# A change to a kernel

A Trainium2 kernel in Tile. Each change is traced through the code before it is run; then its result is given, and at the end why.

## The inputs

From the reference program:

~~~python
D_MODEL = 1024
BATCH = 1
SEQ = 512
DEPTH = 1
D_CONV = D_MODEL // 2
CONV_W = 3
D_RWKV = D_MODEL // 2
HEAD_SIZE = 64
N_HEADS = D_RWKV // HEAD_SIZE
DECAY_LORA = 64
ICLR_LORA = 64
GATE_LORA = 128
GN_EPS = 64e-5
D_FF = 2816
RMS_EPS = 1e-6
COLS_A = 3 * D_CONV
COLS_B = 3 * D_RWKV + DECAY_LORA + ICLR_LORA + GATE_LORA
COLS_G = 2 * D_MODEL
COLS_IN = COLS_A + COLS_B + COLS_G
SPLIT_B = [D_RWKV, 2 * D_RWKV, 3 * D_RWKV, 3 * D_RWKV + DECAY_LORA, 3 * D_RWKV + DECAY_LORA + ICLR_LORA]
kernel_name = "hybrid_shortconv_rwkv7_macaron"
_first_inputs = setup_inputs
_narrow_inputs = setup_inputs
~~~

The reference program's inputs, by name, type and shape:

~~~text
x: float32 [1, 512, 1024]
ffn1_norm: float32 [1, 1024]
ffn1_w_gate: float32 [1, 1024, 2816]
ffn1_w_up: float32 [1, 1024, 2816]
ffn1_w_down: float32 [1, 2816, 1024]
mix_norm: float32 [1, 1024]
w_in: float32 [1, 1024, 5376]
conv_w: float32 [1, 3, 512]
w_out_a: float32 [1, 512, 1024]
mu_b: float32 [1, 1792]
w0: float32 [1, 512]
w_decay_up: float32 [1, 64, 512]
a0: float32 [1, 512]
w_iclr_up: float32 [1, 64, 512]
w_gate_up: float32 [1, 128, 512]
k_k: float32 [1, 512]
k_a: float32 [1, 512]
r_k: float32 [1, 8, 64]
ln_x_w: float32 [1, 512]
ln_x_b: float32 [1, 512]
w_out_b: float32 [1, 512, 1024]
w_o: float32 [1, 1024, 1024]
ffn2_norm: float32 [1, 1024]
ffn2_w_gate: float32 [1, 1024, 2816]
ffn2_w_up: float32 [1, 1024, 2816]
ffn2_w_down: float32 [1, 2816, 1024]
final_norm: float32 [1024]
~~~

## The kernel

This version passes the check below. Parts that the changes do not touch are left out, as marked.

~~~python
import heapq
import re
from contextlib import ExitStack
import numpy as np
import concourse.bass as bass
import concourse.tile as tile
from concourse import mybir
from concourse._compat import with_exitstack
F32 = mybir.dt.float32
F32R = mybir.dt.float32r
AF = mybir.ActivationFunctionType
ALU = mybir.AluOpType
P = 128
S = 512
D = 1024
KT = D // P
DFF = 2816
FT = DFF // P
HS = 64
NP = 4
NH = 8
NQ = S // P
CH = 64
NC = S // CH
RMS_EPS = 1e-6
GN_EPS = 64e-5
DECAY_C = 0.6065306597126334
DOWN_SPLIT = ((0, 8), (8, 16), (16, 22))
FFN2_TAIL = 3
VEC = {}
# ... lines 31 to 33 left out
    VEC[_n] = _o
    _o += _c
NVEC = _o
CST = {"ident": 0, "blk": 128, "strict": 256, "incl": 384, "off": 512, "scan": 640}
NCST = 640 + S
class Part:
    def __init__(self, tile_, steps=(), arr=None, key=None):
        self.tile, self.steps, self.key = tile_, steps, key
        self.arr = np.zeros(tile_.shape, np.int8) if arr is None else arr
    def __getitem__(self, k):
        return Part(self.tile, self.steps + (lambda ap: ap[k],), self.arr[k], self.key)
    def keyed(self, key):
        return Part(self.tile, self.steps, self.arr, key)
    def bitcast(self, dt):
        return Part(self.tile, self.steps + (lambda ap: ap.bitcast(dt),), self.arr, self.key)
    def unsqueeze(self, d):
        return Part(self.tile, self.steps + (lambda ap: ap.unsqueeze(d),), np.expand_dims(self.arr, d), self.key)
    def broadcast_to(self, shape):
        return Part(self.tile, self.steps + (lambda ap: ap.broadcast_to(shape),), np.broadcast_to(self.arr, shape), self.key)
    def rearrange(self, pat, **ax):
        left, right = [[g.strip("()").split() for g in re.findall(r"\([^)]*\)|\S+", side)] for side in pat.split("->")]
        dims = {}
        for g, n in zip(left, self.arr.shape):
            known = int(np.prod([ax.get(d, 1) for d in g]))
            for d in g:
                dims[d] = ax.get(d, n // known)
        flat = [d for g in left for d in g]
        a = self.arr.reshape([dims[d] for d in flat]).transpose([flat.index(d) for g in right for d in g])
        a = a.reshape([int(np.prod([dims[d] for d in g])) for g in right])
        return Part(self.tile, self.steps + (lambda ap: ap.rearrange(pat, **ax),), a, self.key)
    @property
    def free(self):
        return int(np.prod(self.arr.shape[1:]))
    def real(self):
        ap = self.tile.real()
        for f in self.steps:
            ap = f(ap)
        return ap
class Slot:
    def __init__(self, pool, shape, dt, tag, name):
        self.pool, self.shape, self.dt, self.tag, self.name = pool, tuple(shape), dt, tag, name
        self.users, self.state, self.made = [], {}, None
        self.psum = tag == "ps"
    def real(self):
        if self.made is None:
            self.made = self.pool.tile(list(self.shape), self.dt, tag=f"{self.tag}{self.place}" if self.tag else self.name, name=self.name)
        return self.made
TABLES = {AF.Silu: "silu", AF.Sigmoid: "sigmoid", AF.Tanh: "sigmoid", AF.Exp: "exp", AF.Sqrt: "sqrt"}
class Op:
    __slots__ = ("i", "ways", "deps", "outs", "left", "ready", "slots", "frees", "table", "end", "eng", "start")
class Plan:
    LOAD = 1300.0
    SPARE = {"t2k": ((100, 2), (300, 4), (800, 8))}
    def spare(self, tag, ahead):
        return max([n for d, n in self.SPARE.get(tag, ()) if ahead > d], default=0)
    @staticmethod
    def lag(a, b):
        if a == b == "PE":
            return 0.0
        return 250.0 if b == "PE" else 200.0 if a == "PE" else 130.0
    def __init__(self, tc, caps):
        self.tc, self.caps, self.ops = tc, caps, []
        nc = tc.nc
        self.engines = {"PE": nc.tensor, "DVE": nc.vector, "ACT": nc.scalar, "POOL": nc.gpsimd, "SP": nc.sync}
    @staticmethod
    def cost(eng, method, kw, out, parts):
        n = max([out.free] + [p.free for p in parts]) if eng != "PE" else out.free
        if eng == "PE":
# ... lines 102 to 107 left out
        if eng == "DVE":
            if method == "reciprocal":
                return 70 + 6.25 * n
            if method == "tensor_scalar" or (method == "tensor_copy" and not parts[0].tile.psum):
                return 70 + n / 1.92
            if method == "memset":
                return 10 + n / 1.92
            return (130 if isinstance(kw.get("scalar"), Part) else 70) + n / 0.96
        if eng == "POOL":
            if method == "memset":
                return 40 + n / 1.2
            return 150 + n / 0.475
        return 60.0
    def add(self, ways, out, parts, extra=(), table=None):
        op = Op()
        op.i, op.ways, op.table, op.outs, op.slots, op.frees = len(self.ops), ways, table, [], [], []
        deps = set()
        for p in parts:
            if isinstance(p.tile, Slot):
                for k, (w, rd) in p.tile.state.items():
                    if w is not None and (k is None or p.key is None or k == p.key):
                        deps.add(w)
        for p in [out] + list(extra):
            for k, (w, rd) in p.tile.state.items():
                if k is None or p.key is None or k == p.key:
                    if w is not None:
                        deps.add(w)
                    deps.update(rd)
        for p in parts:
            p.tile.state.setdefault(p.key, [None, set()])[1].add(op.i)
        for p in [out] + list(extra):
            if p.key is None:
                p.tile.state = {None: [op.i, set()]}
            else:
                p.tile.state[p.key] = [op.i, set()]
        for p in parts + [out] + list(extra):
            if not p.tile.users or p.tile.users[-1] != op.i:
                p.tile.users.append(op.i)
                if len(p.tile.users) == 1:
                    op.slots.append(p.tile)
                op.outs.append(p.tile)
        deps.discard(op.i)
        op.deps = deps
        self.ops.append(op)
        return op
    def order(self):
        ops, n = self.ops, len(self.ops)
        succ = [[] for _ in ops]
        for o in ops:
            o.left, o.ready, o.eng = len(o.deps), 0.0, None
            for d in o.deps:
                succ[d].append(o.i)
        tiles = {id(t): t for o in ops for t in o.outs}.values()
        live = {}
# ... lines 162 to 165 left out
        for tag, c in self.caps.items():
            if tag in live and live[tag].max() > c:
                at = int(live[tag].argmax())
                raise ValueError(f"{tag}: {live[tag].max()} live of {c}")
        places = {t: list(range(c)) for t, c in self.caps.items()}
        names = list(self.engines)
        heaps = {e: [] for e in names}
        later, parked = [], {t: {e: [] for e in names} for t in self.caps}
        free_at = {e: 0.0 for e in names}
        table, dma, dge = None, 0.0, 0.0
        front, now, done = 0, 0.0, 0
        out = []
        def enqueue(o):
            for e in o.ways:
                heapq.heappush(heaps[e], o.i)
        def fits(o):
            for t in o.slots:
                if t.tag in self.caps:
                    if not places[t.tag]:
                        return t.tag
                    same = sum(u.tag == t.tag for u in o.slots)
                    if o.i > front and live[t.tag][front:o.i].max() + same + self.spare(t.tag, o.i - front) > self.caps[t.tag]:
                        return t.tag
            return None
        def unpark(tag):
            for h in parked[tag].values():
                while h and ops[h[0]].eng is not None:
                    heapq.heappop(h)
                if h:
                    enqueue(ops[heapq.heappop(h)])
        freed = []
        for o in ops:
            if not o.left:
                enqueue(o)
        while done < n:
# ... lines 201 to 208 left out
            for e in names:
# ... lines 210 to 221 left out
                else:
                    continue
                o.eng, o.start = e, now
                c, emit, size = o.ways[e]
                if e == "ACT" and o.table is not None and o.table != table:
                    table = o.table
                    c += self.LOAD
                free_at[e] = now + c
                o.end = now + c
                if size:
                    dge = max(dge, now + 100) + 450
                    dma = max(dma, dge + 700) + size / 360.0
                    o.end = dma + 900
                for t in o.slots:
                    if t.tag in self.caps:
                        t.place = places[t.tag].pop(0)
                        if o.i > front:
                            live[t.tag][front:o.i] += 1
                out.append(o)
                done += 1
                moved = front
                while front < n and ops[front].eng is not None:
                    front += 1
                for tag in parked if front > moved else sorted({t.tag for t in o.slots if t.tag in parked}):
                    unpark(tag)
                for i in succ[o.i]:
                    s = ops[i]
                    s.left -= 1
                    lag = self.lag(e, next(iter(s.ways)))
                    s.ready = max(s.ready, o.end + lag)
                    if not s.left:
                        heapq.heappush(later, (s.ready, i))
                for t in o.outs:
                    t.left -= 1
                    if not t.left and t.tag in self.caps:
                        heapq.heappush(freed, (o.end + 200.0, t.users[0], t.name, t))
            if any(heaps[e] and free_at[e] <= now for e in names):
                continue
# ... lines 260 to 268 left out
    def issue(self):
        last = {}
        for o in self.order():
            ins = o.ways[o.eng][1]().ins
            if o.eng in last:
                self.tc.add_manual_dep(ins, last[o.eng], mybir.DependencyInfo(mybir.DependencyClass.NoSync, mybir.DependencyReason.DATA),
                                       reason="plan")
            last[o.eng] = ins.name
def real(v):
    return v.real() if isinstance(v, Part) else v
class Recorder:
    OUT = ("out", "ap")
    def __init__(self, plan, *names):
        self.plan, self.names = plan, names
# ... lines 283 to 295 left out
                m = {"copy": "copy" if e == "ACT" else "tensor_copy"}.get(method, method)
# ... lines 297 to 299 left out
                def emit(e=e, m=m):
                    k = {a: real(v) for a, v in kw.items()}
                    if m == "memset":
                        return getattr(self.plan.engines[e], m)(k["out"], k["constant"])
                    return getattr(self.plan.engines[e], m)(**k)
# ... lines 305 to 312 left out
def layer_kernel(ctx: ExitStack, tc: tile.TileContext, xT, vecs, cst, gu1, dn1, win, wout, wo, gu2, dn2, lora, gateup, gfin, out):
    nc = tc.nc
    plan = Plan(tc, {"t2k": 77, "raw": 3, "whi": 3, "wlo": 3, "inv": 2, "ps": 8})
    V, A, G, T, Q = (Recorder(plan, e) for e in ("DVE", "ACT", "POOL", "PE", "SP"))
    VG = Recorder(plan, "DVE", "POOL")
    AV = Recorder(plan, "ACT", "DVE")
    const = ctx.enter_context(tc.tile_pool(name="const", bufs=1))
    wp = ctx.enter_context(tc.tile_pool(name="wp", bufs=1))
    big = ctx.enter_context(tc.tile_pool(name="big", bufs=1))
    inv = ctx.enter_context(tc.tile_pool(name="inv", bufs=1))
    dram = ctx.enter_context(tc.tile_pool(name="dram", bufs=1, space=bass.MemoryType.DRAM))
    psp = ctx.enter_context(tc.tile_pool(name="psp", bufs=1, space=bass.MemoryType.PSUM))
    def t2k(name, shape=None, dt=F32):
        return Part(Slot(big, shape or [P, S], dt, "t2k", name))
    def wide(name):
        return Part(Slot(big, [P, S + 8], F32, "t2k", name))
    def psum(name="ps", shape=None):
        return Part(Slot(psp, shape or [P, S], F32, "ps", name))
    def fixed(name, shape, dt=F32):
        return Part(Slot(const, shape, dt, None, name))
    cs = fixed("cs", [P, NCST])
    vec = fixed("vec", [P, NVEC])
    eps_r = fixed("eps_r", [P, 1])
    lamc = fixed("lamc", [P, NP, NC])
    eps_g = fixed("eps_g", [P, 1])
    oka = fixed("oka", [P, NP])
    omu = fixed("omu", [P, 14])
    one = fixed("one", [P, P])
    ones_r = fixed("ones_r", [P, P], F32R)
    blk_r = fixed("blk_r", [P, P], F32R)
    ident = cs[:, CST["ident"]:CST["ident"] + P]
    blk = cs[:, CST["blk"]:CST["blk"] + P]
    scanm = cs[:, CST["scan"]:CST["scan"] + S]
    def mask4(which):
        m = cs[:, CST[which]:CST[which] + P]
        return m.unsqueeze(1).broadcast_to([P, NQ, P])
    def col(name, i):
        return vec[:, VEC[name] + i:VEC[name] + i + 1]
    Q.dma_start(out=vec, in_=vecs)
    V.memset(eps_r, RMS_EPS)
    V.memset(eps_g, GN_EPS)
    V.tensor_scalar(out=omu, in0=vec[:, VEC["mu_b"]:VEC["mu_b"] + 14], scalar1=-1.0, scalar2=1.0, op0=ALU.mult, op1=ALU.add)
    G.memset(one, 1.0)
    V.tensor_copy(out=ones_r, in_=one)
    V.tensor_scalar(out=oka, in0=vec[:, VEC["k_a"]:VEC["k_a"] + NP], scalar1=-1.0, scalar2=1.0, op0=ALU.mult, op1=ALU.add)
    stream = []
    for ft in range(FT):
# ... lines 360 to 384 left out
    made = []
# ... lines 386 to 401 left out
    def weights(ahead=2):
        i = pos[0]
        pos[0] += 1
        make(i + 1 + ahead)
        w = made[i]
        made[i] = None
        return w
    def mm3(ps, w, x, wsl, xsl, start, stop):
        whi, wlo = (t.keyed(wsl.start // (2 * P)) for t in w)
        xhi, xlo = x
        T.matmul(ps, lhsT=whi[:, wsl], rhs=xhi[:, xsl], start=start, stop=False)
        T.matmul(ps, lhsT=whi[:, wsl], rhs=xlo[:, xsl], start=False, stop=False)
        T.matmul(ps, lhsT=wlo[:, wsl], rhs=xhi[:, xsl], start=False, stop=stop)
    ALL = slice(0, S)
    def sl(i):
        return slice(i * P, (i + 1) * P)
    def scaled(x_t, gcol):
        hi = t2k("xhi", dt=F32R)
        lo = t2k("xlo", dt=F32R)
        A.activation(out=hi, in_=x_t, func=AF.Identity, scale=gcol)
        V.scalar_tensor_tensor(out=lo, in0=x_t, scalar=gcol, in1=hi.bitcast(F32), op0=ALU.mult, op1=ALU.subtract)
        return hi, lo
    def squares(x_t, acc, first):
        if first:
            A.activation(out=acc, in_=x_t, func=AF.Square)
        else:
            sq = t2k("sq")
            A.activation(out=sq, in_=x_t, func=AF.Square)
            G.tensor_tensor(out=acc, in0=acc, in1=sq, op=ALU.add)
    def split(t):
        hi = t2k("hi", dt=F32R)
        lo = t2k("lo", dt=F32R)
        AV.copy(out=hi, in_=t)
        VG.tensor_tensor(out=lo, in0=t, in1=hi.bitcast(F32), op=ALU.subtract)
        return hi, lo
    def total(mat, t):
        hi, lo = split(t)
        ps = psum("ps_sum")
        T.matmul(ps, lhsT=mat, rhs=hi, start=True, stop=False)
        T.matmul(ps, lhsT=mat, rhs=lo, start=False, stop=True)
        return ps
    def norm_rstd(acc):
        ps = total(ones_r, acc)
        rt = t2k("root")
        A.activation(out=rt, in_=ps, func=AF.Sqrt, scale=1.0 / D, bias=eps_r)
        rs = t2k("rstd")
        V.reciprocal(out=rs, in_=rt)
        return rs
# ... lines 450 to 483 left out
    V.tensor_scalar(out=half, in0=rs, scalar1=0.5, scalar2=None, op0=ALU.mult)
    Q.dma_start(out=cs, in_=cst)
    V.tensor_copy(out=blk_r, in_=blk)
# ... lines 487 to 490 left out
        ps = psum("ps_dn")
# ... lines 492 to 496 left out
        V.tensor_tensor(out=x1, in0=ps, in1=half, op=ALU.mult)
        V.tensor_tensor(out=x1, in0=x1, in1=xs[dt], op=ALU.add)
# ... lines 499 to 507 left out
    def project():
        w = weights()
        ps = psum("ps_in")
        for kt in range(KT):
            mm3(ps, w, xg[kt], sl(kt), ALL, kt == 0, kt == KT - 1)
        return ps
    def shifted(i, name):
        ps = project()
        pb = wide("pb")
        V.memset(pb[:, 0:1], 0.0)
        V.tensor_tensor(out=pb[:, 1:S + 1], in0=ps, in1=rs, op=ALU.mult)
        o = t2k(name)
        A.activation(out=o, in_=pb[:, 1:S + 1], func=AF.Identity, scale=omu[:, i:i + 1])
        V.scalar_tensor_tensor(out=o, in0=pb[:, 0:S], scalar=col("mu_b", i), in1=o, op0=ALU.mult, op1=ALU.add)
        return o
    def ch3(t):
        return t.rearrange("p (c t) -> p c t", t=CH)
    ld = shifted(12, "ld")
    A.activation(out=ld[0:HS], in_=ld[0:HS], func=AF.Tanh)
    sig_w, iclr = [], []
    for p in range(NP):
        ps = psum("ps_lw")
        T.matmul(ps, lhsT=lw[0:HS, sl(p)], rhs=ld[0:HS], start=True, stop=True)
        s_ = t2k("sigw")
        A.activation(out=s_, in_=ps, func=AF.Sigmoid, bias=col("w0", p))
        sig_w.append(s_)
        ps = psum("ps_la")
        T.matmul(ps, lhsT=lw[HS:P, sl(p)], rhs=ld[HS:P], start=True, stop=True)
        s_ = t2k("iclr")
        A.activation(out=s_, in_=ps, func=AF.Sigmoid, bias=col("a0", p))
        iclr.append(s_)
    lam, ilam = [], []
    for p in range(NP):
        c_ = t2k("cum")
        V.tensor_tensor_scan(out=c_, data0=scanm, data1=sig_w[p], initial=0.0, op0=ALU.mult, op1=ALU.add)
        l_ = wide("lam").rearrange("p (c t) -> p c t", t=CH + 1)
        V.memset(l_[:, :, 0:1], 1.0)
        A.activation(out=l_[:, :, 1:CH + 1], in_=ch3(c_), func=AF.Exp, scale=-DECAY_C)
        V.tensor_copy(out=lamc[:, p], in_=l_[:, :, CH])
        lam.append(l_)
        i_ = t2k("ilam")
        A.activation(out=i_, in_=c_, func=AF.Exp, scale=DECAY_C)
        ilam.append(i_)
    at, bh, kh, rt_, bf = [], [], [], [], []
    for p in range(NP):
        k_ = shifted(4 + p, "k")
        kk = t2k("kk")
        A.activation(out=kk, in_=k_, func=AF.Identity, scale=col("k_k", p))
        sq = t2k("sq")
        A.activation(out=sq, in_=k_, func=AF.Square, scale=col("k_k", p))
        ps = total(blk_r, sq)
        rt = t2k("root")
        A.activation(out=rt, in_=ps, func=AF.Sqrt)
        V.tensor_scalar(out=rt, in0=rt, scalar1=1e-12, scalar2=None, op0=ALU.max)
        V.reciprocal(out=rt, in_=rt)
        V.tensor_tensor(out=kk, in0=kk, in1=rt, op=ALU.mult)
        a_ = t2k("at")
        V.scalar_tensor_tensor(out=ch3(a_), in0=lam[p][:, :, 0:CH], scalar=-1.0, in1=ch3(kk), op0=ALU.mult, op1=ALU.mult)
        at.append(a_)
        b_ = t2k("bh")
        G.tensor_tensor(out=b_, in0=iclr[p], in1=ilam[p], op=ALU.mult)
        V.tensor_tensor(out=b_, in0=b_, in1=kk, op=ALU.mult)
        bh.append(b_)
        A.activation(out=iclr[p], in_=iclr[p], func=AF.Identity, scale=col("k_a", p), bias=oka[:, p:p + 1])
        G.tensor_tensor(out=k_, in0=k_, in1=iclr[p], op=ALU.mult)
        h_ = t2k("kh")
        G.tensor_tensor(out=h_, in0=k_, in1=ilam[p], op=ALU.mult)
        kh.append(h_)
        bf.append(k_)
    def tri(lhs, rhs, e):
        ps = psum("ps_t")
        kr = slice(HS * e, HS * e + HS)
        for q in range(NQ):
            T.matmul(ps[:, sl(q)], lhsT=lhs[kr, sl(q)], rhs=rhs[kr, sl(q)], start=True, stop=True)
        return ps.rearrange("p (q t) -> p q t", t=P)
    dg = Part(Slot(inv, [P, NH * NQ, 32], F32, "inv", "dg"))
    noff = []
    for h in range(NH):
        ps = tri(bh[h // 2], at[h // 2], h % 2)
        for b in range(4):
            A.copy(out=dg[32 * b:32 * b + 32, NQ * h:NQ * h + NQ, :], in_=ps[32 * b:32 * b + 32, :, 32 * b:32 * b + 32])
        n_ = t2k("noff", [P, NQ, P])
        V.tensor_tensor(out=n_, in0=ps, in1=mask4("off"), op=ALU.mult)
        noff.append(n_)
    ln = Part(Slot(inv, [P, 32, 32], F32, "inv", "ln"))
    V.transpose(out=ln.rearrange("p i j -> p (i j)"), in_=dg.rearrange("p s t -> p t s"))
    wi = Part(Slot(inv, [P, 32, 32], F32, "inv", "wi"))
    G.memset(wi, 0.0)
    G.memset(wi.rearrange("p i j -> p (i j)")[:, 0:1024:33], 1.0)
    for m in range(31):
        n = 31 - m
        tmp = t2k("tmp", [P, 256])
        tv = tmp[:, 0:n * (m + 1)].rearrange("p (i j) -> p i j", j=m + 1)
        V.tensor_tensor(out=tv, in0=ln[:, m + 1:32, m:m + 1].broadcast_to([P, n, m + 1]),
                        in1=wi[:, m:m + 1, 0:m + 1].broadcast_to([P, n, m + 1]), op=ALU.mult)
        V.tensor_tensor(out=wi[:, m + 1:32, 0:m + 1], in0=wi[:, m + 1:32, 0:m + 1], in1=tv, op=ALU.add)
    uo = Part(Slot(inv, [P, 32, 32], F32, "inv", "uo"))
    V.transpose(out=uo.rearrange("p i s -> p (i s)"), in_=wi.rearrange("p i j -> p (i j)"))
    ubd = []
    for h in range(NH):
        u_ = t2k("ubd", [P, NQ, P])
        G.memset(u_, 0.0)
        for b in range(4):
            r_ = slice(32 * b, 32 * b + 32)
            A.copy(out=u_[r_, :, r_], in_=uo[r_, :, NQ * h:NQ * h + NQ].rearrange("p t q -> p q t"))
        ubd.append(u_)
    for p in range(NP):
        r_ = shifted(p, "r")
        V.scalar_tensor_tensor(out=bf[p], in0=r_, scalar=col("r_k", p), in1=bf[p], op0=ALU.mult, op1=ALU.mult)
        G.tensor_tensor(out=ch3(r_), in0=ch3(r_), in1=lam[p][:, :, 1:CH + 1], op=ALU.mult)
        rt_.append(r_)
    vc, bon = [], []
    for p in range(NP):
        v_ = shifted(8 + p, "v")
        ps = total(blk_r, v_)
        c_ = t2k("vc")
        V.scalar_tensor_tensor(out=c_, in0=ps, scalar=-1.0 / HS, in1=v_, op0=ALU.mult, op1=ALU.add)
        vc.append(c_)
        ps = total(blk_r, bf[p])
        V.tensor_tensor(out=v_, in0=ps, in1=v_, op=ALU.mult)
        bon.append(v_)
    def flip(src, name):
        ps = psum("ps_x")
        for q in range(NQ):
            T.transpose(out=ps[:, sl(q)], in_=src[:, sl(q)], identity=ident)
        return ps.rearrange("p (q c) -> p q c", c=P)
    ys = []
    si, fm, em = [None] * NH, [None] * NH, [None] * NH
    for p in range(NP):
        pa = flip(at[p], "at")
        rhs = [t2k("rhs", [P, NQ, P]) for _ in range(2)]
        for e in range(2):
            A.copy(out=rhs[e][:, :, HS * e:HS * e + HS], in_=pa[:, :, HS * e:HS * e + HS])
        tok = []
        for src in (vc[p], bh[p], kh[p]):
            t_ = t2k("tok", [P, NQ, P])
            A.copy(out=t_, in_=flip(src, "tok"))
            tok.append(t_)
        v_t, b_t, k_t = tok
        pk = psum("ps_tv").rearrange("p (e q v) -> p e q v", e=2, q=NQ)
        for e in range(2):
            ps = tri(kh[p], at[p], e)
            n_ = t2k("tak", [P, NQ, P])
            V.tensor_tensor(out=n_, in0=ps, in1=mask4("strict"), op=ALU.mult)
            for q in range(NQ):
                T.matmul(pk[:, e, q, :], lhsT=n_[:, q, :], rhs=v_t[:, q, HS * e:HS * e + HS], start=True, stop=True)
        for e in range(2):
            A.copy(out=rhs[e][:, :, HS * (1 - e):HS * (1 - e) + HS], in_=pk[:, e])
        for e in range(2):
            h = 2 * p + e
            kr = slice(HS * e, HS * e + HS)
            vr = slice(HS * (1 - e), HS * (1 - e) + HS)
            pq = psum("ps_pq").rearrange("p (q x) -> p q x", x=P)
            for q in range(NQ):
                T.matmul(pq[:, q, :], lhsT=ubd[h][:, q, :], rhs=rhs[e][:, q, :], start=q == 0, stop=False, skip_group_check=True)
            p0 = t2k("pq0", [P, NQ, P])
            A.copy(out=p0, in_=pq)
            pz = psum("ps_z").rearrange("p (q x) -> p q x", x=P)
            for q in range(NQ):
                T.matmul(pz[:, q, :], lhsT=noff[h][:, q, :], rhs=p0[:, q, :], start=True, stop=True)
            z_ = t2k("z", [P, NQ, P])
            V.tensor_copy(out=z_, in_=pz)
            for q in range(NQ):
                T.matmul(pq[:, q, :], lhsT=ubd[h][:, q, :], rhs=z_[:, q, :], start=False, stop=True, skip_group_check=True)
            pf = t2k("pq", [P, NQ, P])
            A.copy(out=pf, in_=pq)
            tr = []
            for src in (bh[p], kh[p]):
                ps = tri(src, rt_[p], e)
                n_ = t2k("tr", [P, NQ, P])
                V.tensor_tensor(out=n_, in0=ps, in1=mask4("incl"), op=ALU.mult)
                tr.append(n_)
            ps = psum("ps_f")
            for q in range(NQ):
                T.matmul(ps[:, sl(q)], lhsT=pf[:, q, :], rhs=tr[0][:, q, :], start=q == 0, stop=False, skip_group_check=True)
                T.matmul(ps[vr, sl(q)], lhsT=v_t[:, q, kr], rhs=tr[1][:, q, :], start=False, stop=True, skip_group_check=True)
            f_ = t2k("fm")
            V.tensor_tensor(out=f_[kr], in0=ps[kr], in1=rt_[p][kr], op=ALU.add)
            A.copy(out=f_[vr], in_=ps[vr])
            fm[h] = f_
            e_ = t2k("em", [P, NC, HS])
            ev = e_.rearrange("p (q c) k -> p c q k", c=2)
            pe = [psum("ps_e") for _ in range(2)]
            for q in range(NQ):
                for c in range(2):
                    cr = slice(CH * c, CH * c + CH)
                    o_ = slice(q * HS, q * HS + HS)
                    T.matmul(pe[c][:, o_], lhsT=pf[cr, q, :], rhs=b_t[cr, q, kr], start=q == 0, stop=False, skip_group_check=True)
                    T.matmul(pe[c][vr, o_], lhsT=v_t[cr, q, kr], rhs=k_t[cr, q, kr], start=False, stop=True,
                                    skip_group_check=True)
            for c in range(2):
                pv = pe[c][:, 0:NQ * HS].rearrange("p (q k) -> p q k", k=HS)
                V.tensor_tensor(out=ev[kr, c], in0=pv[kr], in1=ident[kr, kr].unsqueeze(1).broadcast_to([HS, NQ, HS]), op=ALU.add)
                A.copy(out=ev[vr, c], in_=pv[vr])
            em[h] = e_
            s_ = t2k("si", [P, NC, HS])
            G.memset(s_[kr, 0:1, :], 0.0)
            G.tensor_copy(out=s_[vr], in_=ident[vr, vr].unsqueeze(1).broadcast_to([HS, NC, HS]))
            si[h] = s_
        for c in range(NC - 1):
            for e in range(2):
                h = 2 * p + e
                kr = slice(HS * e, HS * e + HS)
                ps = psum("ps_s")
                T.matmul(ps[kr, 0:HS], lhsT=em[h][:, c, :], rhs=si[h][:, c, :].keyed(c), start=True, stop=True)
                A.activation(out=si[h][kr, c + 1, :].keyed(c + 1), in_=ps[kr, 0:HS], func=AF.Copy, scale=lamc[kr, p, c:c + 1])
        if p == 0:
            lg = shifted(13, "lg")
            A.activation(out=lg, in_=lg, func=AF.Sigmoid)
        ps = psum("ps_y")
        for e in range(2):
            h = 2 * p + e
            kr = slice(HS * e, HS * e + HS)
            for c in range(NC):
                T.matmul(ps[kr, c * CH:c * CH + CH], lhsT=si[h][:, c, :].keyed(c), rhs=fm[h][:, c * CH:c * CH + CH], start=True, stop=True)
        sq = t2k("sq")
        A.activation(out=sq, in_=ps, func=AF.Square)
        y_ = t2k("y")
        V.tensor_copy(out=y_, in_=ps)
        pv = total(blk_r, sq)
        rt = t2k("root")
        A.activation(out=rt, in_=pv, func=AF.Sqrt, scale=1.0 / HS, bias=eps_g)
        V.reciprocal(out=rt, in_=rt)
        V.tensor_tensor(out=y_, in0=y_, in1=rt, op=ALU.mult)
        A.activation(out=y_, in_=y_, func=AF.Identity, scale=col("ln_x_w", p), bias=col("ln_x_b", p))
        V.tensor_tensor(out=y_, in0=y_, in1=bon[p], op=ALU.add)
        ps = psum("ps_g")
        T.matmul(ps, lhsT=gw[:, sl(p)], rhs=lg, start=True, stop=True)
        V.tensor_tensor(out=y_, in0=y_, in1=ps, op=ALU.mult)
        ys.append(split(y_))
    rs2 = t2k("rs2")
    V.tensor_tensor(out=rs2, in0=rs, in1=rs, op=ALU.mult)
# ... lines 740 to 762 left out
    def gate(name):
        ps = project()
        g_ = t2k(name)
        V.tensor_tensor(out=g_, in0=ps, in1=rs, op=ALU.mult)
        A.activation(out=g_, in_=g_, func=AF.Sigmoid)
        return g_
# ... lines 769 to 787 left out
        ps = psum("ps_ob")
# ... lines 789 to 791 left out
        V.tensor_tensor(out=m_, in0=ps, in1=mb[dt], op=ALU.mult)
        V.tensor_tensor(out=m_, in0=m_, in1=ma[dt], op=ALU.add)
        hi = t2k("mhi", dt=F32R)
        lo = t2k("mlo", dt=F32R)
        A.copy(out=hi, in_=m_)
        V.tensor_tensor(out=lo, in0=m_, in1=hi.bitcast(F32), op=ALU.subtract)
# ... lines 798 to 803 left out
        ps = psum("ps_wo")
# ... lines 805 to 808 left out
        V.tensor_tensor(out=x2, in0=ps, in1=x2, op=ALU.add)
# ... lines 810 to 812 left out
    for hf in range(2):
# ... lines 814 to 817 left out
    ps = psum("ps_rc")
# ... lines 819 to 821 left out
    A.activation(out=hc, in_=ps[:, 0:NQ], func=AF.Sqrt, scale=1.0 / D, bias=eps_r)
    V.reciprocal(out=hc, in_=hc)
    V.tensor_scalar(out=hc, in0=hc, scalar1=0.5, scalar2=None, op0=ALU.mult)
# ... lines 825 to 827 left out
        for hf in range(2):
# ... lines 829 to 835 left out
    def down(ft, q, w, halves):
        hhi, hlo = hs[ft]
        whi, wlo = w
        for lh, r, k in ((hhi, whi, 0), (hhi, wlo, 1), (hlo, whi, 2)):
            for hf in halves:
                T.matmul(accs[q][hf], lhsT=lh[:, sl(q)], rhs=r[:, hf * S:(hf + 1) * S],
                         start=ft == 0 and k == 0, stop=ft == FT - 1 and k == 2)
# ... lines 843 to 850 left out
        for hf in range(2):
# ... lines 852 to 860 left out
        V.tensor_tensor(out=ss[:, 0:1], in0=ss[:, 0:1], in1=ss[:, 1:2], op=ALU.add)
        A.activation(out=ss[:, 0:1], in_=ss[:, 0:1], func=AF.Sqrt, scale=1.0 / D, bias=eps_r)
        V.reciprocal(out=ss[:, 0:1], in_=ss[:, 0:1])
        A.activation(out=og[0], in_=og[0], func=AF.Copy, scale=ss[:, 0:1])
        V.tensor_scalar(out=og[1], in0=og[1], scalar1=ss[:, 0:1], scalar2=None, op0=ALU.mult)
        for hf in range(2):
            Q.dma_start(out=out[q * P:(q + 1) * P, hf * S:(hf + 1) * S], in_=og[hf])
    plan.issue()
def _layout(np, inp):
    f = {k: np.asarray(v) for k, v in inp.items()}
    w = {k: v[0] for k, v in f.items() if k not in ("x", "final_norm")}
    o = {}
    o["xT"] = f["x"][0].T.reshape(KT, P, S)
    def cols(v):
        return v.reshape(-1, P).T
# ... lines 876 to 878 left out
    i = np.arange(P)
    row, cl = i[:, None], i[None, :]
    same = row // CH == cl // CH
    blocks = [row == cl, same, same & (row < cl), same & (row <= cl), same & (row // 32 < cl // 32),
              np.broadcast_to((np.arange(S) % CH != 0)[None, :], (P, S))]
    o["cst"] = np.concatenate([np.broadcast_to(b, (P, b.shape[1])) for b in blocks], axis=1).astype(np.float32)
    def gu(g, u):
        s = np.stack([g, u])
        return s.reshape(2, KT, P, FT, P).transpose(3, 2, 0, 1, 4).reshape(FT, P, 2 * D)
# ... lines 888 to 899 left out
_INS = ["xT", "vecs", "cst", "gu1", "dn1", "win", "wout", "wo", "gu2", "dn2", "lora", "gateup", "gfin"]
def kernel(**inputs):
# ... lines 902 to 907 left out
    for name in _INS:
        a = lay[name]
        arrays[f"in_{name}_dram"] = a
        args.append(nc.dram_tensor(f"in_{name}_dram", a.shape, mybir.dt.from_np(a.dtype), kind="ExternalInput").ap())
    args.append(nc.dram_tensor("out_0_dram", (S, D), F32, kind="ExternalOutput").ap())
# ... lines 913 to 918 left out
~~~

## The check

Each version is built for the chip and then run in the instruction-level simulator with its race detector on. The run must end, and the outputs must be finite and agree with the reference within bounds. A version can fail by a data race, a semaphore race, a deadlock, NaN or inf, wrong values, a read of memory that it has not written, or a refusal by the build. The simulator fills memory that was never written with NaN and refuses most reads of bytes that still belong to an earlier tile. Tile gives a tile its slot at its first write; tiles of one tag take their slots in the order in which the code first writes them, while other ready work may be reordered; a deadlock over slots is found when the kernel is built. The race detector takes semaphore waits and drains, with what follows from them, as order. Queue order serves between TensorE's matmuls and transposes, except in the row-tile case below; on another engine it does not order a compute instruction's write after an earlier compute instruction's read, whatever the distance. It also counts as data races, when nothing orders them, two engines on one PSUM bank and 32-partition quadrant, reads included; two matmuls from different row tiles of one tiling mode into one bank and quadrant; and two Pool instructions in which different Q7 cores both read or both write the same 16 partitions, the cores being counted from each operand's start partition. A wait on an engine's compute instruction covers its earlier compute instructions. Most reads of SBUF or PSUM bytes last written under another tensor's name are refused, padding included.

## Change 1, to the kernel above

~~~diff
--- before.py
+++ after.py
@@ -34,8 +34,9 @@
     VEC[_n] = _o
     _o += _c
 NVEC = _o
-CST = {"ident": 0, "blk": 128, "strict": 256, "incl": 384, "off": 512, "scan": 640}
-NCST = 640 + S
+CST = {"ident": 0, "blk": 128, "strict": 256, "incl": 320, "scan": 384}
+NCST = 384 + S
+HC = NC // 2
 class Part:
     def __init__(self, tile_, steps=(), arr=None, key=None):
         self.tile, self.steps, self.key = tile_, steps, key
@@ -343,9 +344,9 @@
     ident = cs[:, CST["ident"]:CST["ident"] + P]
     blk = cs[:, CST["blk"]:CST["blk"] + P]
     scanm = cs[:, CST["scan"]:CST["scan"] + S]
-    def mask4(which):
-        m = cs[:, CST[which]:CST[which] + P]
-        return m.unsqueeze(1).broadcast_to([P, NQ, P])
+    def mask4(which, rows):
+        m = cs[rows, CST[which]:CST[which] + CH]
+        return m.unsqueeze(1).broadcast_to([m.arr.shape[0], HC, CH])
     def col(name, i):
         return vec[:, VEC[name] + i:VEC[name] + i + 1]
     Q.dma_start(out=vec, in_=vecs)
@@ -548,7 +549,9 @@
         i_ = t2k("ilam")
         A.activation(out=i_, in_=c_, func=AF.Exp, scale=DECAY_C)
         ilam.append(i_)
-    at, bh, kh, rt_, bf = [], [], [], [], []
+    ar, bk, bf = [], [], []
+    def ch4(t, hf):
+        return t.rearrange("p (c t) -> p c t", t=CH)[:, HC * hf:HC * hf + HC, :]
     for p in range(NP):
         k_ = shifted(4 + p, "k")
         kk = t2k("kk")
@@ -561,34 +564,37 @@
         V.tensor_scalar(out=rt, in0=rt, scalar1=1e-12, scalar2=None, op0=ALU.max)
         V.reciprocal(out=rt, in_=rt)
         V.tensor_tensor(out=kk, in0=kk, in1=rt, op=ALU.mult)
-        a_ = t2k("at")
-        V.scalar_tensor_tensor(out=ch3(a_), in0=lam[p][:, :, 0:CH], scalar=-1.0, in1=ch3(kk), op0=ALU.mult, op1=ALU.mult)
-        at.append(a_)
+        ar.append([t2k("ar", [P, 2, HC, CH]) for _ in range(2)])
+        bk.append([t2k("bk", [P, HC, 2, CH]) for _ in range(2)])
         b_ = t2k("bh")
         G.tensor_tensor(out=b_, in0=iclr[p], in1=ilam[p], op=ALU.mult)
-        V.tensor_tensor(out=b_, in0=b_, in1=kk, op=ALU.mult)
-        bh.append(b_)
+        for hf in range(2):
+            V.scalar_tensor_tensor(out=ar[p][hf][:, 0].keyed("a"), in0=lam[p][:, HC * hf:HC * hf + HC, 0:CH], scalar=-1.0,
+                                   in1=ch4(kk, hf), op0=ALU.mult, op1=ALU.mult)
+            V.tensor_tensor(out=bk[p][hf][:, :, 0].keyed("b"), in0=ch4(b_, hf), in1=ch4(kk, hf), op=ALU.mult)
         A.activation(out=iclr[p], in_=iclr[p], func=AF.Identity, scale=col("k_a", p), bias=oka[:, p:p + 1])
         G.tensor_tensor(out=k_, in0=k_, in1=iclr[p], op=ALU.mult)
-        h_ = t2k("kh")
-        G.tensor_tensor(out=h_, in0=k_, in1=ilam[p], op=ALU.mult)
-        kh.append(h_)
+        for hf in range(2):
+            G.tensor_tensor(out=bk[p][hf][:, :, 1].keyed("k"), in0=ch4(k_, hf), in1=ch4(ilam[p], hf), op=ALU.mult)
         bf.append(k_)
-    def tri(lhs, rhs, e):
-        ps = psum("ps_t")
-        kr = slice(HS * e, HS * e + HS)
-        for q in range(NQ):
-            T.matmul(ps[:, sl(q)], lhsT=lhs[kr, sl(q)], rhs=rhs[kr, sl(q)], start=True, stop=True)
-        return ps.rearrange("p (q t) -> p q t", t=P)
     dg = Part(Slot(inv, [P, NH * NQ, 32], F32, "inv", "dg"))
     noff = []
     for h in range(NH):
-        ps = tri(bh[h // 2], at[h // 2], h % 2)
+        p, e = h // 2, h % 2
+        kr = slice(HS * e, HS * e + HS)
+        ps = psum("ps_t")[:, 0:NQ * CH].rearrange("p (q t) -> p q t", t=CH)
+        for c in range(NC):
+            hf, j = c // HC, c % HC
+            T.matmul(ps[CH * (c % 2):CH * (c % 2) + CH, c // 2, :], lhsT=bk[p][hf][kr, j, 0].keyed("b"),
+                     rhs=ar[p][hf][kr, 0, j].keyed("a"), start=True, stop=True)
         for b in range(4):
-            A.copy(out=dg[32 * b:32 * b + 32, NQ * h:NQ * h + NQ, :], in_=ps[32 * b:32 * b + 32, :, 32 * b:32 * b + 32])
-        n_ = t2k("noff", [P, NQ, P])
-        V.tensor_tensor(out=n_, in0=ps, in1=mask4("off"), op=ALU.mult)
-        noff.append(n_)
+            A.copy(out=dg[32 * b:32 * b + 32, NQ * h:NQ * h + NQ, :], in_=ps[32 * b:32 * b + 32, :, 32 * (b % 2):32 * (b % 2) + 32])
+        if e == 0:
+            n_ = t2k("noff", [P, 2, NQ, CH])
+            G.memset(n_, 0.0)
+            noff.append(n_)
+        for c in range(2):
+            A.copy(out=n_[CH * c:CH * c + 32, e, :, 32 * c:32 * c + 32], in_=ps[CH * c:CH * c + 32, :, 32:CH])
     ln = Part(Slot(inv, [P, 32, 32], F32, "inv", "ln"))
     V.transpose(out=ln.rearrange("p i j -> p (i j)"), in_=dg.rearrange("p s t -> p t s"))
     wi = Part(Slot(inv, [P, 32, 32], F32, "inv", "wi"))
@@ -603,6 +609,8 @@
         V.tensor_tensor(out=wi[:, m + 1:32, 0:m + 1], in0=wi[:, m + 1:32, 0:m + 1], in1=tv, op=ALU.add)
     uo = Part(Slot(inv, [P, 32, 32], F32, "inv", "uo"))
     V.transpose(out=uo.rearrange("p i s -> p (i s)"), in_=wi.rearrange("p i j -> p (i j)"))
+    un = Part(Slot(wp, [P, 32, 32], F32, "raw", "un"))
+    V.transpose(out=un.rearrange("p j s -> p (j s)"), in_=wi.rearrange("p i j -> p j i"))
     ubd = []
     for h in range(NH):
         u_ = t2k("ubd", [P, NQ, P])
@@ -611,11 +619,26 @@
             r_ = slice(32 * b, 32 * b + 32)
             A.copy(out=u_[r_, :, r_], in_=uo[r_, :, NQ * h:NQ * h + NQ].rearrange("p t q -> p q t"))
         ubd.append(u_)
+    for h in range(NH):
+        p, e = h // 2, h % 2
+        if e == 0:
+            y_ = t2k("ioff", [P, 2, NQ, CH])
+            G.memset(y_, 0.0)
+        ps = psum("ps_i").rearrange("p (k q s) -> p k q s", k=4, q=NQ)
+        for q in range(NQ):
+            T.matmul(ps[0:CH, 0, q, :], lhsT=noff[p][:, e, q, :], rhs=un[:, :, NQ * h + q], start=True, stop=True)
+        for c in range(2):
+            A.copy(out=y_[CH * c + 32:CH * c + CH, e, :, 32 * c:32 * c + 32], in_=ps[32 * c:32 * c + 32, 0])
+        ps = psum("ps_i").rearrange("p (k q s) -> p k q s", k=4, q=NQ)
+        for q in range(NQ):
+            T.matmul(ps[0:CH, 0, q, :], lhsT=y_[:, e, q, :], rhs=uo[:, :, NQ * h + q], start=True, stop=True)
+        for c in range(2):
+            A.copy(out=ubd[h][CH * c:CH * c + 32, :, CH * c + 32:CH * c + CH], in_=ps[32 * c:32 * c + 32, 0])
     for p in range(NP):
         r_ = shifted(p, "r")
         V.scalar_tensor_tensor(out=bf[p], in0=r_, scalar=col("r_k", p), in1=bf[p], op0=ALU.mult, op1=ALU.mult)
-        G.tensor_tensor(out=ch3(r_), in0=ch3(r_), in1=lam[p][:, :, 1:CH + 1], op=ALU.mult)
-        rt_.append(r_)
+        for hf in range(2):
+            G.tensor_tensor(out=ar[p][hf][:, 1].keyed("r"), in0=ch4(r_, hf), in1=lam[p][:, HC * hf:HC * hf + HC, 1:CH + 1], op=ALU.mult)
     vc, bon = [], []
     for p in range(NP):
         v_ = shifted(8 + p, "v")
@@ -626,80 +649,72 @@
         ps = total(blk_r, bf[p])
         V.tensor_tensor(out=v_, in0=ps, in1=v_, op=ALU.mult)
         bon.append(v_)
-    def flip(src, name):
-        ps = psum("ps_x")
+    ys = []
+    si, fe = [None] * NH, [None] * NH
+    lo_h, hi_h = slice(0, CH), slice(CH, P)
+    for p in range(NP):
+        cols_ = [slice(HS * e, HS * e + HS) for e in range(2)]
+        xx = [[t2k("xx", [P, HC, P]) for _ in range(2)] for _ in range(2)]
+        rr = [[t2k("rr", [P, HC, P]) for _ in range(2)] for _ in range(2)]
+        rhs = [t2k("rhs", [P, NQ, P]) for _ in range(2)]
+        tak = [t2k("tak", [P, 2, HC, CH]) for _ in range(2)]
+        ps = psum("ps_x").rearrange("p (q c) -> p q c", c=P)
         for q in range(NQ):
-            T.transpose(out=ps[:, sl(q)], in_=src[:, sl(q)], identity=ident)
-        return ps.rearrange("p (q c) -> p q c", c=P)
-    ys = []
-    si, fm, em = [None] * NH, [None] * NH, [None] * NH
-    for p in range(NP):
-        pa = flip(at[p], "at")
-        rhs = [t2k("rhs", [P, NQ, P]) for _ in range(2)]
+            T.transpose(out=ps[:, q], in_=ar[p][q // 2][:, 0, 2 * (q % 2):2 * (q % 2) + 2].rearrange("p c t -> p (c t)").keyed("a"),
+                        identity=ident)
         for e in range(2):
-            A.copy(out=rhs[e][:, :, HS * e:HS * e + HS], in_=pa[:, :, HS * e:HS * e + HS])
-        tok = []
-        for src in (vc[p], bh[p], kh[p]):
-            t_ = t2k("tok", [P, NQ, P])
-            A.copy(out=t_, in_=flip(src, "tok"))
-            tok.append(t_)
-        v_t, b_t, k_t = tok
+            A.copy(out=rhs[e][:, :, cols_[e]].keyed("a"), in_=ps[:, :, cols_[e]])
+        ps = psum("ps_x").rearrange("p (q c) -> p q c", c=P)
+        for q in range(NQ):
+            T.transpose(out=ps[:, q], in_=vc[p][:, sl(q)], identity=ident)
+        for hf in range(2):
+            for e in range(2):
+                G.memset(xx[e][hf][hi_h, :, cols_[e]].keyed("z"), 0.0)
+                for c in range(2):
+                    A.copy(out=xx[e][hf][hi_h, c:HC:2, cols_[1 - e]].keyed(f"v{c}"),
+                           in_=ps[CH * c:CH * c + CH, 2 * hf:2 * hf + 2, cols_[e]])
+        for e in range(2):
+            for hf in range(2):
+                ps = psum("ps_t").rearrange("p (c i t) -> p c i t", i=2, t=CH)
+                for j in range(HC):
+                    T.matmul(ps[:, j], lhsT=bk[p][hf][cols_[e], j].rearrange("p i t -> p (i t)"), rhs=ar[p][hf][cols_[e], :, j, :],
+                             start=True, stop=True)
+                V.tensor_tensor(out=tak[hf][hi_h, e].keyed(e), in0=ps[hi_h, :, 0, :], in1=mask4("strict", hi_h), op=ALU.mult)
+                V.tensor_tensor(out=rr[e][hf][:, :, 0:CH].keyed("t"), in0=ps[:, :, 1, :], in1=mask4("incl", slice(0, P)), op=ALU.mult)
         pk = psum("ps_tv").rearrange("p (e q v) -> p e q v", e=2, q=NQ)
         for e in range(2):
-            ps = tri(kh[p], at[p], e)
-            n_ = t2k("tak", [P, NQ, P])
-            V.tensor_tensor(out=n_, in0=ps, in1=mask4("strict"), op=ALU.mult)
-            for q in range(NQ):
-                T.matmul(pk[:, e, q, :], lhsT=n_[:, q, :], rhs=v_t[:, q, HS * e:HS * e + HS], start=True, stop=True)
+            for c in range(NC):
+                hf, j = c // HC, c % HC
+                T.matmul(pk[CH * (c % 2):CH * (c % 2) + CH, e, c // 2, :], lhsT=tak[hf][hi_h, e, j, :].keyed(e),
+                         rhs=xx[e][hf][hi_h, j, cols_[1 - e]].keyed(f"v{c % 2}"), start=True, stop=True)
         for e in range(2):
-            A.copy(out=rhs[e][:, :, HS * (1 - e):HS * (1 - e) + HS], in_=pk[:, e])
+            A.copy(out=rhs[e][:, :, cols_[1 - e]].keyed("v"), in_=pk[:, e])
+        for hf in range(2):
+            ps = psum("ps_x").rearrange("p (q c) -> p q c", c=P)
+            for j in range(HC):
+                T.transpose(out=ps[:, j], in_=bk[p][hf][:, j].rearrange("p i t -> p (i t)"), identity=ident)
+            for e in range(2):
+                AV.copy(out=rr[e][hf][:, :, CH:P].keyed("k"), in_=ps[:, :, cols_[e]])
         for e in range(2):
             h = 2 * p + e
-            kr = slice(HS * e, HS * e + HS)
-            vr = slice(HS * (1 - e), HS * (1 - e) + HS)
+            kr, vr = cols_[e], cols_[1 - e]
             pq = psum("ps_pq").rearrange("p (q x) -> p q x", x=P)
             for q in range(NQ):
-                T.matmul(pq[:, q, :], lhsT=ubd[h][:, q, :], rhs=rhs[e][:, q, :], start=q == 0, stop=False, skip_group_check=True)
-            p0 = t2k("pq0", [P, NQ, P])
-            A.copy(out=p0, in_=pq)
-            pz = psum("ps_z").rearrange("p (q x) -> p q x", x=P)
-            for q in range(NQ):
-                T.matmul(pz[:, q, :], lhsT=noff[h][:, q, :], rhs=p0[:, q, :], start=True, stop=True)
-            z_ = t2k("z", [P, NQ, P])
-            V.tensor_copy(out=z_, in_=pz)
-            for q in range(NQ):
-                T.matmul(pq[:, q, :], lhsT=ubd[h][:, q, :], rhs=z_[:, q, :], start=False, stop=True, skip_group_check=True)
-            pf = t2k("pq", [P, NQ, P])
-            A.copy(out=pf, in_=pq)
-            tr = []
-            for src in (bh[p], kh[p]):
-                ps = tri(src, rt_[p], e)
-                n_ = t2k("tr", [P, NQ, P])
-                V.tensor_tensor(out=n_, in0=ps, in1=mask4("incl"), op=ALU.mult)
-                tr.append(n_)
-            ps = psum("ps_f")
-            for q in range(NQ):
-                T.matmul(ps[:, sl(q)], lhsT=pf[:, q, :], rhs=tr[0][:, q, :], start=q == 0, stop=False, skip_group_check=True)
-                T.matmul(ps[vr, sl(q)], lhsT=v_t[:, q, kr], rhs=tr[1][:, q, :], start=False, stop=True, skip_group_check=True)
-            f_ = t2k("fm")
-            V.tensor_tensor(out=f_[kr], in0=ps[kr], in1=rt_[p][kr], op=ALU.add)
-            A.copy(out=f_[vr], in_=ps[vr])
-            fm[h] = f_
-            e_ = t2k("em", [P, NC, HS])
-            ev = e_.rearrange("p (q c) k -> p c q k", c=2)
-            pe = [psum("ps_e") for _ in range(2)]
-            for q in range(NQ):
+                T.matmul(pq[:, q, :], lhsT=ubd[h][:, q, :], rhs=rhs[e][:, q, :], start=True, stop=True)
+            for hf in range(2):
                 for c in range(2):
-                    cr = slice(CH * c, CH * c + CH)
-                    o_ = slice(q * HS, q * HS + HS)
-                    T.matmul(pe[c][:, o_], lhsT=pf[cr, q, :], rhs=b_t[cr, q, kr], start=q == 0, stop=False, skip_group_check=True)
-                    T.matmul(pe[c][vr, o_], lhsT=v_t[cr, q, kr], rhs=k_t[cr, q, kr], start=False, stop=True,
-                                    skip_group_check=True)
-            for c in range(2):
-                pv = pe[c][:, 0:NQ * HS].rearrange("p (q k) -> p q k", k=HS)
-                V.tensor_tensor(out=ev[kr, c], in0=pv[kr], in1=ident[kr, kr].unsqueeze(1).broadcast_to([HS, NQ, HS]), op=ALU.add)
-                A.copy(out=ev[vr, c], in_=pv[vr])
-            em[h] = e_
+                    AV.copy(out=xx[e][hf][lo_h, c:HC:2, :].keyed(f"p{c}"), in_=pq[CH * c:CH * c + CH, 2 * hf:2 * hf + 2, :])
+            fe[h] = []
+            for hf in range(2):
+                ps = psum("ps_f").rearrange("p (c x) -> p c x", x=P)
+                for j in range(HC):
+                    T.matmul(ps[:, j, :], lhsT=xx[e][hf][:, j, :], rhs=rr[e][hf][:, j, :], start=True, stop=True)
+                f_ = t2k("fe", [P, HC, P])
+                V.tensor_tensor(out=f_[kr, :, 0:CH].keyed("f"), in0=ps[kr, :, 0:CH], in1=ar[p][hf][kr, 1], op=ALU.add)
+                V.tensor_tensor(out=f_[kr, :, CH:P].keyed("e"), in0=ps[kr, :, CH:P],
+                                in1=ident[kr, kr].unsqueeze(1).broadcast_to([HS, HC, HS]), op=ALU.add)
+                A.copy(out=f_[vr].keyed("v"), in_=ps[vr])
+                fe[h].append(f_)
             s_ = t2k("si", [P, NC, HS])
             G.memset(s_[kr, 0:1, :], 0.0)
             G.tensor_copy(out=s_[vr], in_=ident[vr, vr].unsqueeze(1).broadcast_to([HS, NC, HS]))
@@ -709,7 +724,7 @@
                 h = 2 * p + e
                 kr = slice(HS * e, HS * e + HS)
                 ps = psum("ps_s")
-                T.matmul(ps[kr, 0:HS], lhsT=em[h][:, c, :], rhs=si[h][:, c, :].keyed(c), start=True, stop=True)
+                T.matmul(ps[kr, 0:HS], lhsT=fe[h][c // HC][:, c % HC, CH:P], rhs=si[h][:, c, :].keyed(c), start=True, stop=True)
                 A.activation(out=si[h][kr, c + 1, :].keyed(c + 1), in_=ps[kr, 0:HS], func=AF.Copy, scale=lamc[kr, p, c:c + 1])
         if p == 0:
             lg = shifted(13, "lg")
@@ -719,7 +734,8 @@
             h = 2 * p + e
             kr = slice(HS * e, HS * e + HS)
             for c in range(NC):
-                T.matmul(ps[kr, c * CH:c * CH + CH], lhsT=si[h][:, c, :].keyed(c), rhs=fm[h][:, c * CH:c * CH + CH], start=True, stop=True)
+                T.matmul(ps[kr, c * CH:c * CH + CH], lhsT=si[h][:, c, :].keyed(c), rhs=fe[h][c // HC][:, c % HC, 0:CH],
+                         start=True, stop=True)
         sq = t2k("sq")
         A.activation(out=sq, in_=ps, func=AF.Square)
         y_ = t2k("y")
@@ -879,7 +895,7 @@
     i = np.arange(P)
     row, cl = i[:, None], i[None, :]
     same = row // CH == cl // CH
-    blocks = [row == cl, same, same & (row < cl), same & (row <= cl), same & (row // 32 < cl // 32),
+    blocks = [row == cl, same, (row % CH < cl)[:, :CH], (row % CH <= cl)[:, :CH],
               np.broadcast_to((np.arange(S) % CH != 0)[None, :], (P, S))]
     o["cst"] = np.concatenate([np.broadcast_to(b, (P, b.shape[1])) for b in blocks], axis=1).astype(np.float32)
     def gu(g, u):
~~~

### Trace

1. The hunks, in order.
- `CST`, `NCST`, `HC = 4`, `mask4`, `blocks`: 64-column masks, read per row range.
- k loop: `at`, `bh`, `kh`, `rt_` become `ar[p][hf]` [P,2,4,64] (keys "a", "r") and `bk[p][hf]` [P,4,2,64] (keys "b", "k"), tag t2k.
- `tri` removed; `ps_t` written per chunk; `noff` per pair, memset plus ScalarE copies.
- `un` (tag raw); new loop with `ioff`, `ps_i`, writing the off-diagonal blocks of `ubd`.
- r product goes to `ar[..][:, 1]`.
- Pair loop: new `xx`, `rr`, `tak`, `fe`, keyed `rhs`; accumulation groups removed.
- State and output matmuls read `fe`.

2. Constants. Widths 128+128+64+64 = 384 match `"scan": 384`. For `hi_h`, `row % CH < cl` gives s < t within a chunk. Consistent.

3. First `ps_t`. c=0 writes partitions 0–63, q=0; c=5 writes 64–127, q=2; c=7 writes 64–127, q=3. All 256 columns are written on all partitions. `e` is fixed per tile, so one row tile feeds each bank. Block b=3 reads partitions 96–127, columns 32–63: the second diagonal block of the odd chunk. Correct.

4. Is the merged inverse right? `uo[(b,j), i, s] = W[i,j]`, and `un[(b,i), j, s] = W[i,j]` from `"p i j -> p j i"`. `noff[64c+s, 32c+t] = L21[t,s]`. The first `ps_i` gives `[32c+t, j] = (L21·W1)[t,j]`, copied to partitions 64c+32+t. The second gives `[32c+j, i] = (W2·L21·W1)[i,j]`, copied to `ubd[64c+j, :, 64c+32+i]`, the transposed block that `lhsT` needs. The memsets of `n_` and `y_` are unkeyed first writes and cover what the K=128 matmuls read. The copies shift partitions between quadrant starts (0→32, 32→96); the Trainium skill does not say whether ScalarE limits this. No `weights()` call falls inside the life of `un`, so it adds one raw tile against a cap of 3.

5. Pair loop values. `xx[e][hf][hi_h, c:HC:2, cols_[1 - e]]` takes q = 2hf, 2hf+1 at parity c; chunk 7 is hf=1, j=3, key "v1", the key `pk` reads with `c % 2`. The second `ps_t` has rows (b,k) and columns (a,r); `tak` takes k·a strict, `rr` "t" takes (b,k)·r inclusive. `pk` uses row tile 64 throughout. `ps_f` contracts [P|Q; 0|v] with [tr_b|bᵀ; tr_k|kᵀ], which equals the two removed accumulations. `xx` is covered by z, v0, v1, p0, p1 and `rr` by t, k; the readers are unkeyed, so `p.key is None` makes them depend on every writer. Every new matmul is `start=True, stop=True`. The Trainium skill (PSUM — Partial Sum Buffer) states that such a flag clears bits and keeps data, so neighbouring outputs in a bank survive.

6. PSUM readers. `AV.copy` and the `f_` ops can put ScalarE and VectorE on one bank; they read one tile, and Tile serialises same-bank pairs within a tensor. The `xx` memset starts at partition 64.

7. t2k count. `ar`+`bk` are 16, as were the four old lists; `noff` falls from 8 to 4 and ends earlier; the pair loop peaks near 12–14 tiles. No growth against 77.

8. Who reserves a slot? In `add`, `if len(p.tile.users) == 1: op.slots.append(p.tile)`: only the first user in source order passes `fits` and runs `t.place = places[t.tag].pop(0)`. A second keyed writer looks for `k is None or p.key is None or k == p.key`. On a new tile whose state holds only "t", a write keyed "k" matches nothing. It has no dependency on the first writer and no slot to wait for. `si` avoids this by an unkeyed memset; `ar`, `bk`, `xx`, `rr`, `rhs`, `tak` and `fe` all begin with a keyed write.

9. Can the second writer run first?
- `bk`: "b" needs `kk` after `total`, Sqrt, max, a reciprocal costed 70+6.25·512 = 3270 ns, and a multiply. "k" needs only `k_ *= iclr` (150+512/0.475 ≈ 1230 ns). So "k" is planned some microseconds before "b".
- `rr[e][hf]` for p=0: "k" needs only the `ps_x` transposes of `bk[0]`, ready after the first k projection, and one PSUM place. "t" needs `ar` "r", which comes from `shifted(0, "r")`, four projections later in the weight stream. Any TensorE gap in that span lets the transposes and the `AV.copy` go early.

10. What follows from that? `issue` emits in planned order, and `real()` calls `pool.tile(..., tag=f"{self.tag}{self.place}")` at the early "k" copy, with the place that "t" receives later. Between the two, each k trip opens about 12 tiles (`pb`, `k`, `kk`, `sq`, `hi`, `lo`, `root`, two `ar`, two `bk`, `bh`), and the inverse opens 31 `tmp`. With `xg`, `lam`, `ilam`, `iclr`, `bf`, `ar`, `bk` live, the free places are far fewer than those allocations. The place that reaches `rr` has then most likely served another tile Y inside that span. `big` has `bufs=1`.
- If Y is first written after the early copy, Y waits for the release of `rr`. That release needs `ps_f`, hence `pq`, `ubd` and the inverse, which need Y directly or sit behind Y's writer in the `reason="plan"` chain. A cycle.
- If Y is still live at the early copy, the copy waits for Y's release, and every later instruction on its engine waits with it; a user of Y on that chain closes the cycle too.
For `bk` the span is short, and a long-free place can escape.

11. The pick loop of `order`, the return of freed places, `make` and the recorder are left out; nothing printed links a keyed writer to the first user, and `o.left` is fixed from `o.deps` at the top of `order`.

12. Weighing. Values, coverage, row tiles and space close in steps 2–7. The open fault is the unreserved early write of steps 8–10, strongest for the `rr` "k" copy. It depends on the planned schedule, so it is likely and not certain, but the plan has seven tile kinds and four pairs in which to meet it. A slot cycle is found at build, before any run could show a race or a stale read. The partition-shifted ScalarE copies are a lesser risk of refusal. The forecast is a deadlock over t2k slots.

Verdict before the run: it deadlocks (chance of passing: 33 in 100).

### Result

The version deadlocked.

~~~text
DeadlockException: Deadlock detected!
Tile raw_3089 (needed by I-3090, InstDMACopy from kernel.py::305) is waiting for a slot of tag 'raw2' of pool 'wp' (bufs=1); all of that tag's slots are held by raw_2645.
Tile bk_2862 (needed by I-2863, InstTensorTensor from kernel.py::305) is waiting for a slot of tag 't2k75' of pool 'big' (bufs=1); all of that tag's slots are held by ilam_2776.
If the tiles on a line above must be live at the same time, raise bufs= for their tag or give some of them another tag.
  line 929, in kernel: with tile.TileContext(nc) as tc:
~~~

## Trying a fix

Step 8 found this fault, and step 9's `bk` case fits: `bk_2862`, written by `I-2863`, needs `t2k75`, still held by `ilam_2776`. The `raw_3089` line is likely a consequence. A repair in `add` must make every writer depend on the tile's first user, covering all seven keyed kinds.

~~~diff
--- before.py
+++ after.py
@@ -135,4 +135,6 @@
                         deps.add(w)
                     deps.update(rd)
+            if p.tile.users:
+                deps.add(p.tile.users[0])
         for p in parts:
             p.tile.state.setdefault(p.key, [None, set()])[1].add(op.i)
~~~

Every later writer now follows `users[0]`, which reserves the place, so a tile is emitted only after its place was free. Dependencies still point to earlier operations, so no cycle arises, and source-order live counts stay unchanged. Weights written by key may be planned in another order. The remaining risk is a fault the deadlock hid, such as the partition-shifted copies or a value error; recounting the values found none. Chance of passing: 83 in 100.

The patched version passed the check.

The run confirms that ordering each later writer behind the first user removes the deadlock, and that no second fault showed; the patched version was not run on a chip. The patch cures the fault but adds more order than needed. Writes to disjoint parts of a tile give up an overlap in the plan: the `bk` "k" write now follows "b", and the `rr` "k" copy follows "t". The forecast's remark on weights guesses at left-out lines, and its claim that a place is free when its tile is emitted rests on the left-out return of places.

## Why change 1 failed

A place must be reserved by whichever write is planned first. The rule that breaks this stands in the planner, from before the change; the earlier kernel's printed tiles began with unkeyed writes, on which later writers depend. For `bk`, the two "k" writes are also the last readers of `ilam[p]`, so the later "b" reservation can pop that very place, and the "k" write that opens the new tile waits for the release of a tile that it reads itself, likely what happened here.

On a chip. The build stops while the instructions are being ordered, so no program exists and nothing reaches a chip.

The trace in hindsight. Steps 8 and 9 decided it, the second by planning `bk` "k" before "b".

Step 9's "needs only `k_ *= iclr`" is false: the write also reads `ilam[p]`, the tile kind that the message names as holder. Step 12's "strongest for the `rr`" ranked the wrong tile. No run showed the `rr` case; the patched version orders it too.

Steps 7 and 10 guessed live counts, and step 10 rested on the left-out return of places. Step 5's "the readers are unkeyed" is too wide: `pk` reads `xx` under "v0" and "v1", which is harmless, since those writes fill all that it reads. The patched version keeps the partition-shifted copies and passed, so build and simulator accept them.

To carry over. When a tile starts with several writes that carry no dependency on each other, check that the planner reserves its slot at whichever write is scheduled first. Check also whether that write, or one queued behind it, reads a tile whose slot the later reservation can take.
